# A change to a kernel

A Trainium2 kernel in raw Bass for eight cores. Each change is traced through the code before it is run; then its result is given, and at the end why.

## The inputs

From the reference program:

~~~python
D_MODEL = 1024
BATCH = 4
SEQ = 8192
DEPTH = 1
RET_HEADS = 4
RET_DK = 128
RET_DV = 256
RET_CHUNK = 128
SWA_HEADS = 8
SWA_KV_HEADS = 2
SWA_DH = 64
WINDOW = 128
D_FF = 4 * D_MODEL
EPS = 1e-6
RET_QK = RET_HEADS * RET_DK
RET_V = RET_HEADS * RET_DV
SWA_Q = SWA_HEADS * SWA_DH
SWA_KV = SWA_KV_HEADS * SWA_DH
IN_SPLITS = (RET_QK, RET_QK, RET_V, RET_V, SWA_Q, SWA_KV, SWA_KV, D_MODEL, D_MODEL)
D_IN = sum(IN_SPLITS)
SPLIT_IDX = tuple(int(i) for i in np.cumsum(IN_SPLITS)[:-1])
def setup_inputs(seed: int = 0) -> dict:
    key = jax.random.key(seed)
    ks = jax.random.split(key, 13)
    f32 = jnp.float32
    def dense(k, fan_in, fan_out):
        return jax.random.normal(k, (DEPTH, fan_in, fan_out), f32) * (fan_in ** -0.5)
    def gain(k):
        return 1.0 + 0.02 * jax.random.normal(k, (DEPTH, D_MODEL), f32)
    return {
        "x": jax.random.normal(ks[0], (BATCH, SEQ, D_MODEL), f32),
        "pre_mix_norm": gain(ks[1]),
        "w_in": dense(ks[2], D_MODEL, D_IN),
        "w_ret_out": dense(ks[3], RET_V, D_MODEL),
        "w_swa_out": dense(ks[4], SWA_Q, D_MODEL),
        "w_out": dense(ks[5], D_MODEL, D_MODEL),
        "sinks": 0.5 * jax.random.normal(ks[6], (DEPTH, SWA_HEADS), f32),
        "post_mix_norm": gain(ks[7]),
        "pre_mlp_norm": gain(ks[8]),
        "w_up": dense(ks[9], D_MODEL, D_FF),
        "w_down": dense(ks[10], D_FF, D_MODEL),
        "post_mlp_norm": gain(ks[11]),
    }
~~~

## The kernel

This version passes the check below. Parts that the changes do not touch are left out, as marked.

~~~python
import numpy as np
import ml_dtypes
import concourse.bass as bass
import concourse.mybir as mybir
from concourse.bass_utils import run_bass_kernel_spmd
F32 = mybir.dt.float32
BF16 = mybir.dt.bfloat16
ALU = mybir.AluOpType
AF = mybir.ActivationFunctionType
D = 1024
EPS = 1e-6
NT = 32
NP = 32
NI = NT + NP
NG = NT // 4
NGC = NT // 2
QR, KR, VR, GR, QS, KS, VS = 0, 512, 1024, 2048, 3072, 3584, 3712
def _consts(first_half):
    H = 4
    C = 128
    lg = np.log(1.0 - np.exp2(-5.0 - np.arange(H, dtype=np.float64)))
    i = np.arange(C, dtype=np.float64)
    dk = 128.0 ** -0.5
    diff = i[None, :] - i[:, None]
    DT = np.zeros((C, H, C))
    for h in range(H):
        DT[:, h, :] = np.where(diff >= 0, np.exp(lg[h] * np.where(diff >= 0, diff, 0.0)), 0.0) * dk
    GQ = np.zeros((C, H, C))
    for h in range(H):
        GQ[:, h, :] = np.exp(lg[h] * (i + 1.0))[None, :]
    KD = np.zeros((C, H, C))
    for h in range(H):
        KD[:, h, :] = (np.exp(lg[h] * (C - 1.0 - i)) * dk)[:, None]
    cd = [float(np.exp(lg[h] * C)) for h in range(H)]
    Hq = 8
    slopes = np.exp2(-8.0 / Hq * np.arange(1, Hq + 1, dtype=np.float64))
    E = np.zeros((2, 2, C, 4, C))
    for g in range(2):
        for r in range(4):
            sl = slopes[g * 4 + r]
            dist = i[None, :] - i[:, None]
            E[g, 1, :, r, :] = np.where(dist >= 0, np.exp(-sl * np.where(dist >= 0, dist, 0.0)), 0.0)
            dist = i[None, :] + 128.0 - i[:, None]
            E[g, 0, :, r, :] = np.where(dist < 128, np.exp(-sl * np.where(dist < 128, dist, 0.0)), 0.0)
    E0 = E[:, 0].copy()
    if first_half:
        E0[:] = 0.0
    ident = np.eye(128, dtype=np.float32).astype(ml_dtypes.bfloat16)
    return dict(
        c_dt=DT.reshape(C, 512).astype(np.float32),
        c_gq=GQ.reshape(C, 512).astype(np.float32),
        c_kd=KD.reshape(C, 512).astype(np.float32),
        c_e=np.ascontiguousarray(E.transpose(2, 0, 1, 3, 4)).reshape(C, 4 * 512).astype(np.float32),
        c_e0=np.ascontiguousarray(E0.transpose(1, 0, 2, 3)).reshape(C, 2 * 512).astype(np.float32),
        c_ident=ident,
    ), cd
class Sb:
    def __init__(self, nc):
        self.nc = nc
        self.off = 16384 + 256
        self.n = 0
    def __call__(self, shape, dtype, name):
        nb = 4 if dtype == F32 else 2
        for s in shape[1:]:
# ... lines 65 to 69 left out
        return t
    def ring(self, n, shape, dtype, name):
        return [self(shape, dtype, name) for _ in range(n)]
def build():
    nc = bass.Bass("TRN2", target_bir_lowering=False)
    _, cd = _consts(True)
    Tn = NT * 128
    def din(name, shape, dt=F32):
        return nc.dram_tensor(name, list(shape), dt, kind="ExternalInput").ap()
    x_d = din("x", [Tn, D])
    xp_d = din("xprev", [NP * 128, D])
    w_in_d = din("w_in", [D, 5888])
    w_ro_d = din("w_ret_out", [1024, D])
    w_so_d = din("w_swa_out", [512, D])
    w_o_d = din("w_out", [D, D])
    w_up_d = din("w_up", [D, 4096])
    w_dn_d = din("w_down", [4096, D])
# ... lines 87 to 90 left out
    sinks_d = din("sinks", [1, 8])
    c_dt_d = din("c_dt", [128, 512])
    c_gq_d = din("c_gq", [128, 512])
    c_kd_d = din("c_kd", [128, 512])
    c_e_d = din("c_e", [128, 2048])
    c_e0_d = din("c_e0", [128, 1024])
    c_id_d = din("c_ident", [128, 128], BF16)
    out_d = nc.dram_tensor("out", [Tn, D], F32, kind="ExternalOutput").ap()
    xT_d = nc.dram_tensor("xT_s", [NT, 128, 8 * 128], BF16, kind="Internal").ap()
    retT_d = nc.dram_tensor("retT_s", [NT, 128, 8 * 128], BF16, kind="Internal").ap()
    swaT_d = nc.dram_tensor("swaT_s", [NT, 128, 4 * 128], BF16, kind="Internal").ap()
    sem = nc.alloc_semaphore
    bank = [nc.alloc_psum_tensor("bank%d" % i, [128, 512], F32) for i in range(8)]
    bankh = [b[:].bitcast(BF16) for b in bank]
    sb = Sb(nc)
    ident = sb([128, 128], BF16, "ident")
    epst = sb([128, 1], F32, "eps")
    junk = sb([128, 1024], BF16, "junk")
    base = sb.off
    winA = sb([128, 8, 3840], BF16, "winA")
    gpre = sb([128, D], F32, "gpre")
    c_dt = sb([128, 512], F32, "c_dt")
    c_gq = sb([128, 512], F32, "c_gq")
    c_kd = sb([128, 512], F32, "c_kd")
    c_e = sb([128, 2048], F32, "c_e")
    c_e0 = sb([128, 1024], F32, "c_e0")
    ones64 = sb([128, 64], BF16, "ones64")
    sinkc = sb([128, 512], F32, "sinkc")
    sk8 = sb([128, 8], F32, "sk8")
    S = sb([128, 1024], F32, "S")
    Sbf = sb.ring(2, [128, 1024], BF16, "Sbf")
    xin = sb.ring(4, [128, D], F32, "xin")
    xs = sb.ring(2, [128, D], BF16, "xs")
    xT = sb.ring(3, [128, 8, 128], BF16, "xT")
    qrT = sb.ring(2, [128, 4, 128], BF16, "qrT")
    qdT = sb.ring(2, [128, 4, 128], BF16, "qdT")
    krT = sb.ring(2, [128, 4, 128], BF16, "krT")
    qsT = sb.ring(2, [128, 4, 128], BF16, "qsT")
    ksT = sb.ring(3, [128, 128], BF16, "ksT")
    vs = sb.ring(3, [128, 128], BF16, "vs")
    kdec = sb.ring(2, [128, 512], BF16, "kdec")
    v = sb.ring(2, [128, 1024], BF16, "v")
    sg = sb.ring(2, [128, 1024], F32, "sg")
    PT = sb.ring(2, [128, 4, 128], BF16, "PT")
    on = sb.ring(2, [128, 1024], F32, "on")
    ret = sb.ring(2, [128, 1024], BF16, "ret")
    retT = sb.ring(2, [128, 8, 128], BF16, "retT")
    es = sb.ring(2, [128, 512], F32, "es")
    pT = sb.ring(4, [128, 512], BF16, "pT")
    dn = sb.ring(2, [128, 512], F32, "dn")
    dn2 = sb.ring(2, [128, 512], F32, "dn2")
    swaT = sb.ring(2, [128, 512], BF16, "swaT")
    gst = sb.ring(2, [128, 4, 6], F32, "gnst")
    gmv = sb.ring(2, [128, 4, 2], F32, "gnmv")
    grs = sb.ring(2, [128, 4], F32, "gnrs")
    gnb = sb.ring(2, [128, 4], F32, "gnnb")
    fss = sb.ring(4, [128, 4], F32, "fss")
    frs = sb.ring(4, [128, 4], F32, "frs")
    sb.off = base
    wro = sb([128, 8, 1024], BF16, "wro")
    wso = sb([128, 4, 1024], BF16, "wso")
    wg = sb([128, 8, 2048], BF16, "wg")
    wo = sb([128, 8, 1024], BF16, "wo")
    gpm = sb([128, D], F32, "gpm")
    xTg = sb.ring(2, [128, 8, 512], BF16, "xTg")
# ... lines 156 to 166 left out
    sb.off = base
# ... lines 168 to 176 left out
    cxres = sb.ring(2, [128, D], F32, "cxres")
    cxo = sb.ring(2, [128, D], F32, "cxo")
    css = sb.ring(4, [128, 4], F32, "css")
    crs = sb.ring(4, [128, 4], F32, "crs")
    dss = sb.ring(4, [128, 4], F32, "dss")
    drs = sb.ring(4, [128, 4], F32, "drs")
    ld_const = sem("ld_const")
    ld_sk8 = sem("ld_sk8")
    ld_kr, ld_vr, ld_ksvs, ld_qr, ld_gr, ld_qs = [sem("ld_w_" + n) for n in ("kr", "vr", "ksvs", "qr", "gr", "qs")]
    ld_xin = [sem("ld_xin%d" % i) for i in range(4)]
    po_init = sem("po_init")
    ac_sk8 = sem("ac_sk8")
    ve_sink = sem("ve_sink")
# ... lines 190 to 193 left out
        sem(n) for n in ("ac_qr", "ve_qd", "ve_kr", "ac_qs", "ve_ks", "ve_vs", "ve_kd", "ac_v", "ve_v", "ac_g")]
    pe_rs, ve_pt, pe_ss, ac_es, po_p = sem("pe_rs"), sem("ve_pt"), sem("pe_ss"), sem("ac_es"), sem("po_p")
    pe_o, ve_bs, ve_ba, ac_gr, ve_g1, ve_g2, ac_on, ve_ret = [
        sem(n) for n in ("pe_o", "ve_bs", "ve_ba", "ac_gr", "ve_g1", "ve_g2", "ac_on", "ve_ret")]
    pe_kv, ve_S, ac_sb = sem("pe_kv"), sem("ve_S"), sem("ac_sb")
# ... lines 199 to 212 left out
        sem(n) for n in ("ac_bs", "ve_bsum", "ac_brs", "ve_brc", "ve_xo", "po_xo")]
# ... lines 214 to 220 left out
        sem(n) for n in ("ac_css", "ac_crs", "ve_crc", "ve_cxs", "pe_ctr", "ac_cxT")]
    pe_up, ac_rr, po_u, pe_dn = sem("pe_up"), sem("ac_rr"), sem("po_u"), sem("pe_dn")
    ac_ds, ve_dsum, ac_drs, ve_drc, ve_co, po_co = [
        sem(n) for n in ("ac_ds", "ve_dsum", "ac_drs", "ve_drc", "ve_co", "po_co")]
# ... lines 225 to 237 left out
        e.wait_ge(pe_z, 2 * NT)
        e.wait_ge(ac_brs, NT)
        e.wait_ge(ve_xo, 2 * NT)
        e.wait_ge(po_xo, NT)
        for i in range(2):
            e.wait_ge(st_x1[i], 16 * (NT // 2))
    def pe_first(pe):
        pe.wait_ge(ld_const, 16 * 7)
        pe.wait_ge(po_init, 4)
        def transposes(b, src, done):
            for k in range(8):
                ins = pe.transpose(out=bankh[b][:, k * 128:(k + 1) * 128], in_=src[:, k * 128:(k + 1) * 128],
                                   identity=ident[:])
            ins.then_inc(done, 1)
        def tr(i):
            pe.wait_ge(ve_xs, i + 1)
            if i >= 1:
                pe.wait_ge(ac_xT, i)
            if i - 1 >= NP:
                pe.wait_ge(ve_qd, i - NP)
            transposes(5, xs[i % 2], pe_tr)
        def tok(i, c0, n, b, off, done):
            for k in range(8):
                ins = pe.matmul(bank[b][:, off:off + n], lhsT=xT[i % 3][:, k, :], rhs=winA[:, k, c0:c0 + n],
                                start=(k == 0), stop=(k == 7))
            if done is not None:
                ins.then_inc(done, 1)
# ... lines 265 to 271 left out
        def proj(i):
            c = i - NP
            pe.wait_ge(ac_xT, i + 1)
            if c >= 0:
                pe.wait_ge(ld_qr, 16 * 8)
                if c >= 2:
                    pe.wait_ge(ve_dn, c - 1)
                feat(i, QR, 4, 5, pe_qr)
                if c >= 3:
                    pe.wait_ge(ve_rT, c - 2)
                elif c >= 1:
                    pe.wait_ge(ve_kr, c)
                feat(i, KR, 4, 6, pe_kr)
                pe.wait_ge(ld_qs, 16 * 32)
                pe.wait_ge(ve_vs, c + 1)
                feat(i, QS, 4, 7, pe_qs)
            if c >= -1:
                pe.wait_ge(ld_ksvs, 16 * 8)
                if c >= 0:
                    pe.wait_ge(ac_qs, c + 1)
                feat(i, KS, 1, 7, None)
                tok(i, VS, 128, 7, 128, pe_ksvs)
            pe.wait_ge(ld_kr, 16 * 8)
            if c >= 1:
                pe.wait_ge(ve_pt, c)
            elif i >= 1:
                pe.wait_ge(ve_kd, i)
            tok(i, KR, 512, 0, 0, pe_krt)
            pe.wait_ge(ld_vr, 16 * 8)
            if c >= 1:
                pe.wait_ge(ac_es, 4 * (c - 1) + 1)
            elif i >= 1:
                pe.wait_ge(ac_v, i)
            tok(i, VR, 512, 1, 0, pe_v)
            if c >= 1:
                pe.wait_ge(ac_es, 4 * (c - 1) + 2)
            elif i >= 2:
                pe.wait_ge(ve_S, 4 * (i - 2) + 2)
            elif i == 1:
                pe.wait_ge(ve_v, 1)
            tok(i, VR + 512, 512, 2, 0, pe_v)
            if c >= 0:
                pe.wait_ge(ld_gr, 16 * 8)
                if c >= 1:
                    pe.wait_ge(ac_es, 4 * (c - 1) + 3)
                else:
                    pe.wait_ge(ve_S, 4 * (i - 2) + 4)
                tok(i, GR, 512, 3, 0, pe_g)
                if c >= 1:
                    pe.wait_ge(ac_es, 4 * (c - 1) + 4)
                tok(i, GR + 512, 512, 4, 0, pe_g)
        def scores(c):
            pe.wait_ge(ve_kr, c + 1)
# ... lines 325 to 329 left out
            for h in range(4):
                ins = pe.matmul(bank[0][:, h * 128:(h + 1) * 128], lhsT=krT[c % 2][:, h, :], rhs=qrT[c % 2][:, h, :],
                                start=True, stop=True)
            ins.then_inc(pe_rs, 1)
            pe.wait_ge(ac_qs, c + 1)
            pe.wait_ge(ve_ks, c + 2)
# ... lines 336 to 375 left out
        def kv(i):
            pe.wait_ge(ve_kd, i + 1)
            pe.wait_ge(ac_v, i + 1)
            pe.wait_ge(ve_v, i + 1)
            for h in range(4):
                if h == 0:
                    if i + 1 < NI:
                        pe.wait_ge(ve_v, i + 2)
                    if i >= NP:
                        pe.wait_ge(ac_es, 4 * (i - NP) + 2)
                if h == 2:
                    if i + 1 >= NP and i + 1 < NI:
                        pe.wait_ge(ac_g, 2 * (i + 1 - NP) + 1)
                    if i >= NP:
                        pe.wait_ge(ac_es, 4 * (i - NP) + 3)
                    if i >= 1:
                        pe.wait_ge(ve_S, 4 * (i - 1) + 4)
                ins = pe.matmul(bank[2 + h // 2][:, (h % 2) * 256:(h % 2 + 1) * 256],
                                lhsT=kdec[i % 2][:, h * 128:(h + 1) * 128], rhs=v[i % 2][:, h * 256:(h + 1) * 256],
                                start=True, stop=True)
                if h % 2 == 1:
                    ins.then_inc(pe_kv, 1)
        def swaout(c):
# ... lines 399 to 408 left out
            for g in range(2):
# ... lines 410 to 412 left out
                for blk in range(2):
                    ins = pe.matmul(bank[5][g * 64:(g + 1) * 64, :], lhsT=ones64[:], rhs=pT[g * 2 + blk][:],
                                    start=(blk == 0), stop=(blk == 1))
            ins.then_inc(pe_sw, 1)
        def ret_tr(c):
            pe.wait_ge(ve_ret, c + 1)
            if c + 2 < NT:
                pe.wait_ge(ve_kr, c + 3)
            else:
                pe.wait_ge(ve_rT, c)
            transposes(6, ret[c % 2], pe_rt)
        tr(0)
        proj(0)
        tr(1)
        for i in range(NI):
            c = i - NP
            if c >= 0:
                scores(c)
            if i + 1 < NI:
# ... lines 432 to 438 left out
                if c >= 1:
                    ret_tr(c - 1)
            else:
                kv(i)
        ret_tr(NT - 1)
    def act_first(act):
        act.wait_ge(po_init, 4)
        act.wait_ge(ld_sk8, 16)
        act.activation(out=sk8[:], in_=sk8[:], func=AF.Exp).then_inc(ac_sk8, 1)
        def norm(i):
            act.wait_ge(ld_xin[i % 4], 16 * (i // 4 + 1))
            if i >= 2:
                act.wait_ge(pe_tr, i - 1)
            act.activation(out=xs[i % 2][:], in_=xin[i % 4][:], func=AF.Square,
                           accum_out=fss[i % 4][:, 0:1]).then_inc(ac_ss, 1)
            act.wait_ge(ac_ss, i + 1)
            act.activation(out=frs[i % 4][:, 0:1], in_=fss[i % 4][:, 0:1], func=AF.Sqrt, scale=1.0 / D,
                           bias=epst[:, 0:1]).then_inc(ac_rs, 1)
        def tr(i):
            act.wait_ge(pe_tr, i + 1)
            c = i - NP
            if c >= 3:
                act.wait_ge(pe_g, 2 * (c - 3) + 2)
            elif i >= 3:
                act.wait_ge(pe_v, 2 * (i - 3) + 2)
            if c >= 3:
                act.wait_ge(st_xT[c % 3], 16 * (c // 3))
            act.copy(out=xT[i % 3][:], in_=bankh[5][:, 0:1024].rearrange("p (k t) -> p k t", k=8)).then_inc(ac_xT, 1)
        def proj(i):
            c = i - NP
            if c >= 0:
                act.wait_ge(pe_qr, c + 1)
                if c >= 2:
                    act.wait_ge(pe_rs, c - 1)
                act.copy(out=qrT[c % 2][:].rearrange("p h t -> p (h t)"), in_=bank[5][:]).then_inc(ac_qr, 1)
                act.wait_ge(pe_qs, c + 1)
                if c >= 2:
                    act.wait_ge(pe_ss, 4 * (c - 1))
                act.copy(out=qsT[c % 2][:].rearrange("p h t -> p (h t)"), in_=bank[7][:]).then_inc(ac_qs, 1)
            act.wait_ge(pe_v, 2 * i + 1)
            if i >= 2:
                act.wait_ge(pe_kv, 2 * (i - 1))
            act.copy(out=v[i % 2][:, 0:512], in_=bank[1][:]).then_inc(ac_v, 1)
            if c >= 0:
                for hf in range(2):
                    act.wait_ge(pe_g, 2 * c + hf + 1)
                    if c >= 2:
                        act.wait_ge(ve_ret, c - 1)
                    act.activation(out=sg[c % 2][:, hf * 512:(hf + 1) * 512], in_=bank[3 + hf][:],
                                   func=AF.Silu).then_inc(ac_g, 1)
# ... lines 489 to 494 left out
        def o_gn(c):
# ... lines 496 to 501 left out
            for h in range(4):
                act.activation(out=on[c % 2][:, h * 256:(h + 1) * 256],
                               in_=bank[h // 2][:, (h % 2) * 256:(h % 2 + 1) * 256], func=AF.Identity,
                               bias=gnb[c % 2][:, h:h + 1], scale=grs[c % 2][:, h:h + 1]).then_inc(ac_on, 1)
        def state(i):
            c = i - NP
            act.wait_ge(ve_S, 4 * i + 4)
            if c >= 1:
                act.wait_ge(pe_o, 2 * c)
            act.copy(out=Sbf[(c + 1) % 2][:], in_=S[:]).then_inc(ac_sb, 1)
        norm(0)
        norm(1)
        tr(0)
        proj(0)
        tr(1)
        for i in range(NI):
            c = i - NP
            if i + 2 < NI:
                norm(i + 2)
            if c >= 0:
# ... lines 522 to 530 left out
    def dve_first(dve):
        dve.wait_ge(ac_sk8, 1)
        for g in range(2):
            for r in range(4):
                dve.tensor_copy(out=sinkc[g * 64:(g + 1) * 64, r * 128:(r + 1) * 128],
                                in_=sk8[g * 64:(g + 1) * 64, g * 4 + r:g * 4 + r + 1].to_broadcast([64, 128])
                                ).then_inc(ve_sink, 1)
        dve.wait_ge(ld_const, 16 * 7)
        dve.wait_ge(po_init, 4)
        def norm(i):
            dve.wait_ge(ac_rs, i + 1)
            dve.reciprocal(out=frs[i % 4][:, 1:2], in_=frs[i % 4][:, 0:1]).then_inc(ve_rc, 1)
            dve.wait_ge(ve_rc, i + 1)
            dve.scalar_tensor_tensor(out=xs[i % 2][:], in0=xin[i % 4][:], scalar=frs[i % 4][:, 1:2], in1=gpre[:],
                                     op0=ALU.mult, op1=ALU.mult).then_inc(ve_xs, 1)
        def proj(i):
            c = i - NP
            if c >= 0:
                dve.wait_ge(ac_qr, c + 1)
                if c >= 2:
                    dve.wait_ge(pe_o, 2 * (c - 1))
                dve.tensor_tensor(out=qdT[c % 2][:].rearrange("p h t -> p (h t)"), in0=bank[5][:], in1=c_gq[:],
                                  op=ALU.mult).then_inc(ve_qd, 1)
                dve.wait_ge(pe_kr, c + 1)
                if c >= 2:
                    dve.wait_ge(pe_rs, c - 1)
                dve.tensor_copy(out=krT[c % 2][:].rearrange("p h t -> p (h t)"), in_=bank[6][:]).then_inc(ve_kr, 1)
            if c >= -1:
                dve.wait_ge(pe_ksvs, c + 2)
                if c >= 2:
                    dve.wait_ge(pe_ss, 4 * (c - 1))
                    dve.wait_ge(pe_sw, c - 1)
                dve.tensor_copy(out=ksT[c % 3][:], in_=bank[7][:, 0:128]).then_inc(ve_ks, 1)
                dve.tensor_copy(out=vs[c % 3][:], in_=bank[7][:, 128:256]).then_inc(ve_vs, 1)
            dve.wait_ge(pe_krt, i + 1)
            if i >= 2:
                dve.wait_ge(pe_kv, 2 * (i - 1))
            dve.tensor_tensor(out=kdec[i % 2][:], in0=bank[0][:], in1=c_kd[:], op=ALU.mult).then_inc(ve_kd, 1)
            dve.wait_ge(pe_v, 2 * i + 2)
            dve.tensor_copy(out=v[i % 2][:, 512:1024], in_=bank[2][:]).then_inc(ve_v, 1)
# ... lines 571 to 576 left out
        def o_gn(c):
# ... lines 578 to 585 left out
            dve.wait_ge(ac_gr, c + 1)
            dve.reciprocal(out=rsd[:], in_=rsd[:]).then_inc(ve_g1, 1)
            dve.wait_ge(ve_g1, c + 1)
            dve.wait_ge(ve_ba, 4 * c + 4)
            dve.scalar_tensor_tensor(out=nb[:], in0=mv[:, :, 0], scalar=-1.0, in1=rsd[:], op0=ALU.mult,
                                     op1=ALU.mult).then_inc(ve_g2, 1)
            dve.wait_ge(ac_on, 4 * c + 4)
            dve.wait_ge(ac_g, 2 * c + 2)
            if c >= 2:
                dve.wait_ge(pe_rt, c - 1)
            dve.tensor_tensor(out=ret[c % 2][:], in0=on[c % 2][:], in1=sg[c % 2][:], op=ALU.mult).then_inc(ve_ret, 1)
        def state(i):
            c = i - NP
            for h in range(4):
                dve.wait_ge(pe_kv, 2 * i + h // 2 + 1)
                if i >= 1:
                    dve.wait_ge(ve_S, 4 * (i - 1) + h + 1)
                if c >= 0:
                    dve.wait_ge(ac_sb, c + 1)
                dve.scalar_tensor_tensor(out=S[:, h * 256:(h + 1) * 256], in0=S[:, h * 256:(h + 1) * 256], scalar=cd[h],
                                         in1=bank[2 + h // 2][:, (h % 2) * 256:(h % 2 + 1) * 256], op0=ALU.mult,
                                         op1=ALU.add).then_inc(ve_S, 1)
        def swaout(c):
            dve.wait_ge(pe_sw, c + 1)
            dve.wait_ge(ve_sink, 8)
            if c >= 2:
                dve.wait_ge(ve_sw, c - 1)
            dve.tensor_tensor(out=dn[c % 2][:], in0=bank[5][:], in1=sinkc[:], op=ALU.add).then_inc(ve_dn, 1)
            dve.wait_ge(ve_dn, c + 1)
            dve.reciprocal(out=dn2[c % 2][:], in_=dn[c % 2][:]).then_inc(ve_d2, 1)
            dve.wait_ge(ve_d2, c + 1)
            if c >= 2:
                dve.wait_ge(st_swaT[c % 2], 16 * (c // 2))
            dve.tensor_tensor(out=swaT[c % 2][:], in0=bank[4][:], in1=dn2[c % 2][:], op=ALU.mult).then_inc(ve_sw, 1)
        def ret_tr(c):
            dve.wait_ge(pe_rt, c + 1)
            if c >= 2:
                dve.wait_ge(st_retT[c % 2], 16 * (c // 2))
            dve.tensor_copy(out=retT[c % 2][:], in_=bankh[6][:, 0:1024].rearrange("p (k t) -> p k t", k=8)
                            ).then_inc(ve_rT, 1)
        norm(0)
        norm(1)
        proj(0)
        for i in range(NI):
            c = i - NP
            if i + 2 < NI:
                norm(i + 2)
            if c >= 0:
                scores(c)
# ... lines 635 to 639 left out
            if c >= 0:
                swaout(c)
                if c >= 1:
                    ret_tr(c - 1)
        ret_tr(NT - 1)
    def pool_first(pool):
        pool.memset(epst[:], EPS).then_inc(po_init, 1)
        for (s, c0, c1) in ((ld_kr, 512, 1024), (ld_vr, 1024, 2048), (ld_ksvs, 3584, 3840), (ld_qr, 0, 512),
                            (ld_gr, 2048, 3072)):
            for k in range(8):
                pool.dma_start(out=winA[:, k, c0:c1], in_=w_in_d[k * 128:(k + 1) * 128, c0:c1]).then_inc(s, 16)
        for k in range(8):
            for t4 in range(4):
                pool.dma_start(
                    out=winA[:, k, 3072 + t4 * 128:3072 + (t4 + 1) * 128].rearrange("p (g d) -> p g d", g=2, d=64),
                    in_=w_in_d[k * 128:(k + 1) * 128, 3072:3584].rearrange("p (g t d) -> p t g d", g=2, t=4, d=64)[:, t4]
                ).then_inc(ld_qs, 16)
        pool.memset(ones64[:], 1.0).then_inc(po_init, 1)
        pool.memset(S[:], 0.0).then_inc(po_init, 1)
        pool.memset(Sbf[0][:], 0.0).then_inc(po_init, 1)
        pool.wait_ge(ld_const, 16 * 7)
        for c in range(NT):
            for j in range(4):
                g, blk = divmod(j, 2)
                pool.wait_ge(ac_es, 4 * c + j + 1)
                if c >= 1:
                    pool.wait_ge(pe_sw, c)
                if blk == 0 and c == 0:
                    ec = c_e0[:, g * 512:(g + 1) * 512]
                else:
                    ec = c_e[:, j * 512:(j + 1) * 512]
                pool.tensor_tensor(out=pT[j][:], in0=es[j % 2][:], in1=ec, op=ALU.mult).then_inc(po_p, 1)
    def sp_first(sp):
        for t_, d_ in ((c_dt, c_dt_d), (c_gq, c_gq_d), (c_kd, c_kd_d), (c_e, c_e_d), (c_e0, c_e0_d), (ident, c_id_d)):
            sp.dma_start(out=t_[:], in_=d_[:, :]).then_inc(ld_const, 16)
        sp.dma_start(out=gpre[:], in_=g_pre_d[0:1, :].partition_broadcast(128)).then_inc(ld_const, 16)
        sp.dma_start(out=sk8[:], in_=sinks_d[0:1, :].partition_broadcast(128)).then_inc(ld_sk8, 16)
        def load(i):
            src = xp_d[i * 128:(i + 1) * 128, :] if i < NP else x_d[(i - NP) * 128:(i - NP + 1) * 128, :]
            if i >= 4:
                sp.wait_ge(ve_xs, i - 3)
            sp.dma_start(out=xin[i % 4][:], in_=src).then_inc(ld_xin[i % 4], 16)
        def stores(i):
            c = i - NP
            if c >= 0:
                sp.wait_ge(ve_sw, c + 1)
                sp.dma_start(out=swaT_d[c], in_=swaT[c % 2][:]).then_inc(st_swaT[c % 2], 16)
                sp.wait_ge(ac_xT, i + 1)
                sp.dma_start(out=xT_d[c], in_=xT[i % 3][:].rearrange("p k t -> p (k t)")).then_inc(st_xT[c % 3], 16)
                if c >= 1:
                    sp.wait_ge(ve_rT, c)
                    sp.dma_start(out=retT_d[c - 1], in_=retT[(c - 1) % 2][:].rearrange("p k t -> p (k t)")
                                 ).then_inc(st_retT[(c - 1) % 2], 16)
        for i in range(3):
            load(i)
        for i in range(NI):
            if i >= 1:
                stores(i - 1)
            if i + 3 < NI:
                load(i + 3)
        stores(NI - 1)
        sp.wait_ge(ve_rT, NT)
        c = NT - 1
        sp.dma_start(out=retT_d[c], in_=retT[c % 2][:].rearrange("p k t -> p (k t)")).then_inc(st_retT[c % 2], 16)
# ... lines 704 to 764 left out
        ss, rs = ssr[c % 4], rsr[c % 4]
# ... lines 766 to 772 left out
        ss, rs = ssr[c % 4], rsr[c % 4]
# ... lines 774 to 776 left out
        dve.reciprocal(out=rs[:, 1:2], in_=rs[:, 0:1]).then_inc(rcd, 1)
# ... lines 778 to 781 left out
    def act_second(act):
        after_first(act)
        def merge(g, dt):
            n = 8 * g + dt
            b = 4 * (dt % 2)
            act.wait_ge(pe_gr, n + 1)
            if n >= 2:
                act.wait_ge(ve_t1, n - 1)
            act.activation(out=sgr[dt % 2][:], in_=bank[b + 2][:], func=AF.Sigmoid).then_inc(ac_sgr, 1)
            act.wait_ge(pe_gs, n + 1)
            if n >= 2:
                act.wait_ge(ve_t2, n - 1)
            act.activation(out=sgs[dt % 2][:], in_=bank[b + 3][:], func=AF.Sigmoid).then_inc(ac_sgs, 1)
        def out(g):
            for cc in range(4):
                post_act(act, 4 * g + cc, 2 * cc, 2 * cc + 1, bss, brs, pe_z, ac_bs, ve_bsum, ac_brs)
        for g in range(NG):
            merge(g, 0)
            merge(g, 1)
            if g >= 1:
                out(g - 1)
            for dt in range(2, 8):
                merge(g, dt)
        out(NG - 1)
    def dve_second(dve):
        after_first(dve)
        dve.wait_ge(ld_gpm, 16)
        def merge(g, dt):
            n = 8 * g + dt
            b = 4 * (dt % 2)
            if n >= 2:
                dve.wait_ge(po_m, n - 1)
            dve.wait_ge(pe_yr, n + 1)
            dve.wait_ge(ac_sgr, n + 1)
            dve.tensor_tensor(out=t1[dt % 2][:], in0=bank[b][:], in1=sgr[dt % 2][:], op=ALU.mult).then_inc(ve_t1, 1)
            dve.wait_ge(pe_ys, n + 1)
            dve.wait_ge(ac_sgs, n + 1)
            dve.tensor_tensor(out=t2[dt % 2][:], in0=bank[b + 1][:], in1=sgs[dt % 2][:], op=ALU.mult).then_inc(ve_t2, 1)
        def out(g):
            for cc in range(4):
                c = 4 * g + cc
                if c >= 2:
                    dve.wait_ge(st_x1[c % 2], 16 * (c // 2))
                post_dve(dve, c, 2 * cc, 2 * cc + 1, bss, brs, gpm, xo[c % 2], ac_bs, ve_bsum, ac_brs, ve_brc, ve_xo)
        for g in range(NG):
            merge(g, 0)
            merge(g, 1)
            if g >= 1:
                out(g - 1)
            for dt in range(2, 8):
                merge(g, dt)
        out(NG - 1)
# ... lines 834 to 872 left out
        sp.dma_start(out=gpm[:], in_=g_pm_d[0:1, :].partition_broadcast(128)).then_inc(ld_gpm, 16)
# ... lines 874 to 978 left out
    def dve_third(dve):
        after_second(dve)
        dve.wait_ge(ld_gc, 32)
        def prep(g):
            for cc in range(2):
                c = 2 * g + cc
                dve.wait_ge(ac_crs, c + 1)
                dve.reciprocal(out=crs[c % 4][:, 1:2], in_=crs[c % 4][:, 0:1]).then_inc(ve_crc, 1)
                dve.wait_ge(ve_crc, c + 1)
                dve.scalar_tensor_tensor(out=cxs[c % 2][:], in0=cxin[c % 2][:], scalar=crs[c % 4][:, 1:2], in1=gpl[:],
                                         op0=ALU.mult, op1=ALU.mult).then_inc(ve_cxs, 1)
        prep(0)
        for g in range(NGC):
            if g + 1 < NGC:
                prep(g + 1)
            for cc in range(2):
                c = 2 * g + cc
                if c >= 2:
                    dve.wait_ge(st_out[c % 2], 16 * (c // 2))
                post_dve(dve, c, 4 + 2 * cc, 5 + 2 * cc, dss, drs, gpml, cxo[c % 2], ac_ds, ve_dsum, ac_drs, ve_drc, ve_co)
    def pool_third(pool):
        after_second(pool)
        for q in range(4):
            for k in range(8):
                pool.dma_start(out=wup[:, k, q * 1024:(q + 1) * 1024],
                               in_=w_up_d[k * 128:(k + 1) * 128, q * 1024:(q + 1) * 1024]).then_inc(ld_wup[q], 16)
        for j in range(8):
            pool.dma_start(out=wdn[:, j * 4:(j + 1) * 4, :],
                           in_=w_dn_d[j * 512:(j + 1) * 512, :].rearrange("(j p) c -> p j c", p=128)
                           ).then_inc(ld_wdn[j // 2], 16)
        for g in range(NGC):
            for ft in range(32):
                n = 32 * g + ft
                pool.wait_ge(ac_rr, n + 1)
                if g >= 1 and ft == 0:
                    pool.wait_ge(pe_dn, 4 * g)
                pool.tensor_tensor(out=uT[:, ft, :], in0=rr[n % 2][:], in1=rr[n % 2][:], op=ALU.mult).then_inc(po_u, 1)
            for cc in range(2):
                c = 2 * g + cc
                pool.wait_ge(ve_co, 2 * c + 2)
                pool.wait_ge(ld_cr[c % 2], 16 * (c // 2 + 1))
                pool.tensor_tensor(out=cxo[c % 2][:], in0=cxo[c % 2][:], in1=cxres[c % 2][:],
                                   op=ALU.add).then_inc(po_co, 1)
    def sp_third(sp):
        after_second(sp)
        sp.dma_start(out=gpl[:], in_=g_pl_d[0:1, :].partition_broadcast(128)).then_inc(ld_gc, 16)
        sp.dma_start(out=gpml[:], in_=g_pml_d[0:1, :].partition_broadcast(128)).then_inc(ld_gc, 16)
        def cx_load(c):
            if c >= 2:
                sp.wait_ge(ve_cxs, c - 1)
            sp.dma_start(out=cxin[c % 2][:], in_=out_d[c * 128:(c + 1) * 128, :]).then_inc(ld_cx[c % 2], 16)
        def cr_load(c):
            if c >= 2:
                sp.wait_ge(po_co, c - 1)
            sp.dma_start(out=cxres[c % 2][:], in_=out_d[c * 128:(c + 1) * 128, :]).then_inc(ld_cr[c % 2], 16)
        cx_load(0)
        cx_load(1)
        for g in range(NGC):
            if g + 1 < NGC:
                cx_load(2 * g + 2)
                cx_load(2 * g + 3)
            cr_load(2 * g)
            cr_load(2 * g + 1)
            for cc in range(2):
                c = 2 * g + cc
                sp.wait_ge(po_co, c + 1)
                sp.wait_ge(ld_cx[c % 2], 16 * (c // 2 + 1))
                sp.dma_start(out=out_d[c * 128:(c + 1) * 128, :], in_=cxo[c % 2][:]).then_inc(st_out[c % 2], 16)
        for i in range(2):
            sp.wait_ge(st_out[i], 16 * (NT // 2))
    with nc.Block() as block:
        @block.tensor
        def _(pe):
            pe_first(pe)
            pe_second(pe)
            pe_third(pe)
        @block.scalar
        def _(act):
            act_first(act)
            act_second(act)
            act_third(act)
        @block.vector
        def _(dve):
            dve_first(dve)
            dve_second(dve)
            dve_third(dve)
        @block.gpsimd
        def _(pool):
            pool_first(pool)
            pool_second(pool)
            pool_third(pool)
        @block.sync
        def _(sp):
            sp_first(sp)
            sp_second(sp)
            sp_third(sp)
    return nc
_W_KEYS = ("w_in", "w_ret_out", "w_swa_out", "w_out", "w_up", "w_down", "pre_mix_norm", "post_mix_norm",
           "pre_mlp_norm", "post_mlp_norm", "sinks")
def make_in_maps(inputs, ncores):
    x = np.asarray(inputs["x"], dtype=np.float32)
    B, Tseq, _ = x.shape
    per_seq = Tseq // (NT * 128)
    assert B * per_seq == ncores
    w = {}
    for k in _W_KEYS:
        a = np.asarray(inputs[k], dtype=np.float32)
        w[k] = np.ascontiguousarray(a[0] if a.ndim == 3 else a.reshape(1, -1))
    cfirst, _ = _consts(True)
    cother, _ = _consts(False)
    maps = []
    for c in range(ncores):
        b, h = divmod(c, per_seq)
        t0 = h * NT * 128
        m = dict(w)
        m["x"] = np.ascontiguousarray(x[b, t0:t0 + NT * 128])
        if h == 0:
            m["xprev"] = np.zeros((NP * 128, D), np.float32)
        else:
            m["xprev"] = np.ascontiguousarray(x[b, t0 - NP * 128:t0])
        m.update(cfirst if h == 0 else cother)
        maps.append(m)
    return maps
def kernel(x, pre_mix_norm, w_in, w_ret_out, w_swa_out, w_out, sinks, post_mix_norm, pre_mlp_norm, w_up, w_down,
           post_mlp_norm):
    inputs = dict(x=x, pre_mix_norm=pre_mix_norm, w_in=w_in, w_ret_out=w_ret_out, w_swa_out=w_swa_out, w_out=w_out,
# ... lines 1105 to 1118 left out
~~~

## The check

Each version is built for the chip and then run in the instruction-level simulator with its race detector on. The run must end, and the outputs must be finite and agree with the reference within bounds. A version can fail by a data race, a semaphore race, a deadlock, NaN or inf, wrong values, a read of memory that it has not written, or a refusal by the build. The simulator fills memory that was never written with NaN and refuses most reads of bytes that still belong to an earlier tile.

## Change 1, to the kernel above

~~~diff
--- before.py
+++ after.py
@@ -10,7 +10,9 @@
 D = 1024
 EPS = 1e-6
 NT = 32
-NP = 32
+NP = 1
+NX = 31
+NGX = (NX + 3) // 4
 NI = NT + NP
 NG = NT // 4
 NGC = NT // 2
@@ -45,6 +47,8 @@
     E0 = E[:, 0].copy()
     if first_half:
         E0[:] = 0.0
+    j = np.arange(NX * C, dtype=np.float64)
+    PD = np.exp(lg[None, :] * (NX * C - 1.0 - j)[:, None]) * dk
     ident = np.eye(128, dtype=np.float32).astype(ml_dtypes.bfloat16)
     return dict(
         c_dt=DT.reshape(C, 512).astype(np.float32),
@@ -53,6 +57,7 @@
         c_e=np.ascontiguousarray(E.transpose(2, 0, 1, 3, 4)).reshape(C, 4 * 512).astype(np.float32),
         c_e0=np.ascontiguousarray(E0.transpose(1, 0, 2, 3)).reshape(C, 2 * 512).astype(np.float32),
         c_ident=ident,
+        c_pd=np.ascontiguousarray(PD.reshape(NX, C, H).transpose(1, 0, 2)).reshape(C, NX * H).astype(np.float32),
     ), cd
 class Sb:
     def __init__(self, nc):
@@ -77,7 +82,7 @@
     def din(name, shape, dt=F32):
         return nc.dram_tensor(name, list(shape), dt, kind="ExternalInput").ap()
     x_d = din("x", [Tn, D])
-    xp_d = din("xprev", [NP * 128, D])
+    xp_d = din("xprev", [(NX + NP) * 128, D])
     w_in_d = din("w_in", [D, 5888])
     w_ro_d = din("w_ret_out", [1024, D])
     w_so_d = din("w_swa_out", [512, D])
@@ -94,6 +99,8 @@
     c_kd_d = din("c_kd", [128, 512])
     c_e_d = din("c_e", [128, 2048])
     c_e0_d = din("c_e0", [128, 1024])
+    gT_d = din("pre_mix_norm_T", [128, 8])
+    c_pd_d = din("c_pd", [128, NX * 4])
     c_id_d = din("c_ident", [128, 128], BF16)
     out_d = nc.dram_tensor("out", [Tn, D], F32, kind="ExternalOutput").ap()
     xT_d = nc.dram_tensor("xT_s", [NT, 128, 8 * 128], BF16, kind="Internal").ap()
@@ -117,11 +124,11 @@
     ones64 = sb([128, 64], BF16, "ones64")
     sinkc = sb([128, 512], F32, "sinkc")
     sk8 = sb([128, 8], F32, "sk8")
-    S = sb([128, 1024], F32, "S")
-    Sbf = sb.ring(2, [128, 1024], BF16, "Sbf")
     xin = sb.ring(4, [128, D], F32, "xin")
     xs = sb.ring(2, [128, D], BF16, "xs")
     xT = sb.ring(3, [128, 8, 128], BF16, "xT")
+    S = sb([128, 1024], F32, "S")
+    shared = sb.off
     qrT = sb.ring(2, [128, 4, 128], BF16, "qrT")
     qdT = sb.ring(2, [128, 4, 128], BF16, "qdT")
     krT = sb.ring(2, [128, 4, 128], BF16, "krT")
@@ -146,6 +153,19 @@
     gnb = sb.ring(2, [128, 4], F32, "gnnb")
     fss = sb.ring(4, [128, 4], F32, "fss")
     frs = sb.ring(4, [128, 4], F32, "frs")
+    Sbf = sb.ring(2, [128, 1024], BF16, "Sbf")
+    sb.off = shared
+    nt = sb([128, 8, 512], F32, "nt")
+    xb = sb.ring(6, [128, 2, D], BF16, "xb")
+    wk = sb([128, 8, 512], BF16, "wk")
+    pxT = sb.ring(2, [128, 8, 128], BF16, "pxT")
+    pkd = sb.ring(8, [128, 512], BF16, "pkd")
+    wkf = sb([128, 8, 512], F32, "wkf")
+    sb.off -= 16384
+    ntb = sb([128, 8, 512], BF16, "ntb")
+    gT = sb([128, 8], F32, "gT")
+    c_pd = sb([128, NX * 4], F32, "c_pd")
+    pss = sb.ring(4, [128, 8], F32, "pss")
     sb.off = base
     wro = sb([128, 8, 1024], BF16, "wro")
     wso = sb([128, 4, 1024], BF16, "wso")
@@ -180,6 +200,12 @@
     crs = sb.ring(4, [128, 4], F32, "crs")
     dss = sb.ring(4, [128, 4], F32, "dss")
     drs = sb.ring(4, [128, 4], F32, "drs")
+    ld_ident, ld_gT, ld_wkf = sem("ld_ident"), sem("ld_gT"), sem("ld_wkf")
+    ld_xp = [sem("ld_xp%d" % i) for i in range(6)]
+    ve_wk, pe_ptr, ac_pxT, ac_pss, ve_pms, ve_pr2, ve_prd = [
+        sem(n) for n in ("ve_wk", "pe_ptr", "ac_pxT", "ac_pss", "ve_pms", "ve_pr2", "ve_prd")]
+    pe_pk, ve_pkd, pe_pn, ve_pn, ac_nb, pe_pS, ve_S0 = [
+        sem(n) for n in ("pe_pk", "ve_pkd", "pe_pn", "ve_pn", "ac_nb", "pe_pS", "ve_S0")]
     ld_const = sem("ld_const")
     ld_sk8 = sem("ld_sk8")
     ld_kr, ld_vr, ld_ksvs, ld_qr, ld_gr, ld_qs = [sem("ld_w_" + n) for n in ("kr", "vr", "ksvs", "qr", "gr", "qs")]
@@ -241,9 +267,162 @@
         e.wait_ge(po_xo, NT)
         for i in range(2):
             e.wait_ge(st_x1[i], 16 * (NT // 2))
+    def pe_prefix(pe):
+        pe.wait_ge(ld_ident, 16)
+        def tr(i):
+            pe.wait_ge(ld_xp[i // 2 % 6], 16 * (i // 12 + 1))
+            if i >= 2:
+                pe.wait_ge(ac_pxT, i - 1)
+            for k in range(8):
+                ins = pe.transpose(out=bankh[i % 2][:, k * 128:(k + 1) * 128],
+                                   in_=xb[i // 2 % 6][:, i % 2, k * 128:(k + 1) * 128], identity=ident[:])
+            ins.then_inc(pe_ptr, 1)
+        def keys(i):
+            pe.wait_ge(ac_pxT, i + 1)
+            if i == 0:
+                pe.wait_ge(ve_wk, 8)
+            if i >= 2:
+                pe.wait_ge(ve_pkd, i - 1)
+            for k in range(8):
+                ins = pe.matmul(bank[2 + i % 2][:], lhsT=pxT[i % 2][:, k, :], rhs=wk[:, k, :],
+                                start=(k == 0), stop=(k == 7))
+            ins.then_inc(pe_pk, 1)
+        def outer(gi, ft):
+            n = 8 * gi + ft
+            pe.wait_ge(ve_pkd, min(4 * gi + 4, NX))
+            if n >= 4:
+                pe.wait_ge(ve_pn, n - 3)
+            for i in range(4 * gi, min(4 * gi + 4, NX)):
+                ins = pe.matmul(bank[4 + n % 4][:], lhsT=xb[i // 2 % 6][:, i % 2, ft * 128:(ft + 1) * 128],
+                                rhs=pkd[i % 8][:], start=(i == 4 * gi), stop=(i == min(4 * gi + 3, NX - 1)))
+            ins.then_inc(pe_pn, 1)
+        tr(0)
+        tr(1)
+        for i in range(NX):
+            keys(i)
+            if i + 2 < NX:
+                tr(i + 2)
+            if i >= 4:
+                outer(i // 4 - 1, 2 * (i % 4))
+                outer(i // 4 - 1, 2 * (i % 4) + 1)
+        done = 8 * (NX // 4 - 1) + 2 * (NX % 4)
+        for n in range(done, 8 * NGX):
+            outer(n // 8, n % 8)
+        pe.wait_ge(ld_vr, 16 * 8)
+        pe.wait_ge(ve_pkd, NX)
+        for ft in range(8):
+            pe.wait_ge(ac_nb, ft + 1)
+            for h in range(4):
+                ins = pe.matmul(bank[h][:, 0:256], lhsT=ntb[:, ft, h * 128:(h + 1) * 128],
+                                rhs=winA[:, ft, VR + h * 256:VR + (h + 1) * 256], start=(ft == 0), stop=(ft == 7))
+        ins.then_inc(pe_pS, 1)
+    def act_prefix(act):
+        for i in range(NX):
+            act.wait_ge(ld_xp[i // 2 % 6], 16 * (i // 12 + 1))
+            if i >= 1:
+                act.wait_ge(ac_pss, i)
+            if i >= 4:
+                act.wait_ge(ve_prd, i - 3)
+            act.activation(out=junk[:], in_=xb[i // 2 % 6][:, i % 2, :], func=AF.Square,
+                           accum_out=pss[i % 4][:, 0:1]).then_inc(ac_pss, 1)
+            act.wait_ge(pe_ptr, i + 1)
+            if i >= 2:
+                act.wait_ge(pe_pk, i - 1)
+            act.copy(out=pxT[i % 2][:], in_=bankh[i % 2][:, 0:1024].rearrange("p (k t) -> p k t", k=8)
+                     ).then_inc(ac_pxT, 1)
+        for ft in range(8):
+            act.wait_ge(ve_pn, 8 * (NGX - 1) + ft + 1)
+            act.activation(out=ntb[:, ft, :], in_=nt[:, ft, :], func=AF.Copy, scale=gT[:, ft:ft + 1]).then_inc(ac_nb, 1)
+    def dve_prefix(dve):
+        dve.wait_ge(ld_wkf, 16 * 8)
+        dve.wait_ge(ld_gT, 32)
+        for k in range(8):
+            dve.tensor_scalar(out=wk[:, k, :], in0=wkf[:, k, :], scalar1=gT[:, k:k + 1], scalar2=None,
+                              op0=ALU.mult).then_inc(ve_wk, 1)
+        def keys(i):
+            ss = pss[i % 4]
+            dve.wait_ge(ac_pss, i + 1)
+            if i >= 4:
+                dve.wait_ge(ve_pkd, i - 3)
+            dve.tensor_scalar(out=ss[:, 1:2], in0=ss[:, 0:1], scalar1=1.0 / D, scalar2=EPS, op0=ALU.mult,
+                              op1=ALU.add).then_inc(ve_pms, 1)
+            dve.wait_ge(ve_pms, i + 1)
+            dve.reciprocal(out=ss[:, 2:3], in_=ss[:, 1:2]).then_inc(ve_pr2, 1)
+            dve.wait_ge(ve_pr2, i + 1)
+            dve.tensor_scalar(out=ss[:, 4:8], in0=c_pd[:, 4 * i:4 * i + 4], scalar1=ss[:, 2:3], scalar2=None,
+                              op0=ALU.mult).then_inc(ve_prd, 1)
+            dve.wait_ge(ve_prd, i + 1)
+            dve.wait_ge(pe_pk, i + 1)
+            if i >= 8:
+                dve.wait_ge(pe_pn, 8 * (i // 4 - 1))
+            dve.tensor_tensor(out=pkd[i % 8][:].rearrange("p (h d) -> p h d", h=4),
+                              in0=bank[2 + i % 2][:].rearrange("p (h d) -> p h d", h=4),
+                              in1=ss[:, 4:8].unsqueeze(2).to_broadcast([128, 4, 128]), op=ALU.mult).then_inc(ve_pkd, 1)
+        def outer(gi, ft):
+            n = 8 * gi + ft
+            dve.wait_ge(pe_pn, n + 1)
+            if gi == 0:
+                dve.tensor_copy(out=nt[:, ft, :], in_=bank[4 + n % 4][:]).then_inc(ve_pn, 1)
+            else:
+                dve.wait_ge(ve_pn, n - 7)
+                dve.tensor_tensor(out=nt[:, ft, :], in0=bank[4 + n % 4][:], in1=nt[:, ft, :], op=ALU.add
+                                  ).then_inc(ve_pn, 1)
+        for i in range(NX):
+            keys(i)
+            if i >= 4:
+                outer(i // 4 - 1, 2 * (i % 4))
+                outer(i // 4 - 1, 2 * (i % 4) + 1)
+        done = 8 * (NX // 4 - 1) + 2 * (NX % 4)
+        for n in range(done, 8 * NGX):
+            outer(n // 8, n % 8)
+        dve.wait_ge(pe_pS, 1)
+        for h in range(4):
+            dve.tensor_copy(out=S[:, h * 256:(h + 1) * 256], in_=bank[h][:, 0:256]).then_inc(ve_S0, 1)
+    def pool_prefix(pool):
+        pool.memset(epst[:], EPS).then_inc(po_init, 1)
+        def load(p):
+            if p >= 6:
+                pool.wait_ge(pe_pn, 8 * ((p - 6) // 2 + 1))
+                pool.wait_ge(pe_ptr, min(2 * (p - 6) + 2, NX))
+                pool.wait_ge(ac_pss, min(2 * (p - 6) + 2, NX))
+            n = min(2, NX - 2 * p)
+            pool.dma_start(out=xb[p % 6][:, 0:n, :],
+                           in_=xp_d[p * 256:p * 256 + n * 128, :].rearrange("(c p) d -> p c d", p=128)
+                           ).then_inc(ld_xp[p % 6], 16)
+        def weights(w, c0, c1):
+            for k in range(8):
+                pool.dma_start(out=winA[:, k, c0:c1], in_=w_in_d[k * 128:(k + 1) * 128, c0:c1]).then_inc(w, 16)
+        for p in range(6):
+            load(p)
+        weights(ld_vr, 1024, 2048)
+        load(6)
+        weights(ld_kr, 512, 1024)
+        load(7)
+        weights(ld_ksvs, 3584, 3840)
+        load(8)
+        weights(ld_qr, 0, 512)
+        load(9)
+        for k in range(8):
+            for t4 in range(4):
+                pool.dma_start(
+                    out=winA[:, k, 3072 + t4 * 128:3072 + (t4 + 1) * 128].rearrange("p (g d) -> p g d", g=2, d=64),
+                    in_=w_in_d[k * 128:(k + 1) * 128, 3072:3584].rearrange("p (g t d) -> p t g d", g=2, t=4, d=64)[:, t4]
+                ).then_inc(ld_qs, 16)
+            if k == 3:
+                load(10)
+        load(11)
+        weights(ld_gr, 2048, 3072)
+        for p in range(12, (NX + 1) // 2):
+            load(p)
+    def sp_prefix(sp):
+        sp.dma_start(out=ident[:], in_=c_id_d[:, :]).then_inc(ld_ident, 16)
+        sp.dma_start(out=gT[:], in_=gT_d[:, :]).then_inc(ld_gT, 16)
+        sp.dma_start(out=c_pd[:], in_=c_pd_d[:, :]).then_inc(ld_gT, 16)
+        for k in range(8):
+            sp.dma_start(out=wkf[:, k, :], in_=w_in_d[k * 128:(k + 1) * 128, KR:KR + 512]).then_inc(ld_wkf, 16)
     def pe_first(pe):
-        pe.wait_ge(ld_const, 16 * 7)
-        pe.wait_ge(po_init, 4)
+        pe.wait_ge(ld_const, 16 * 6)
+        pe.wait_ge(po_init, 2)
         def transposes(b, src, done):
             for k in range(8):
                 ins = pe.transpose(out=bankh[b][:, k * 128:(k + 1) * 128], in_=src[:, k * 128:(k + 1) * 128],
@@ -314,8 +493,6 @@
                 pe.wait_ge(ld_gr, 16 * 8)
                 if c >= 1:
                     pe.wait_ge(ac_es, 4 * (c - 1) + 3)
-                else:
-                    pe.wait_ge(ve_S, 4 * (i - 2) + 4)
                 tok(i, GR, 512, 3, 0, pe_g)
                 if c >= 1:
                     pe.wait_ge(ac_es, 4 * (c - 1) + 4)
@@ -442,7 +619,7 @@
                 kv(i)
         ret_tr(NT - 1)
     def act_first(act):
-        act.wait_ge(po_init, 4)
+        act.wait_ge(po_init, 2)
         act.wait_ge(ld_sk8, 16)
         act.activation(out=sk8[:], in_=sk8[:], func=AF.Exp).then_inc(ac_sk8, 1)
         def norm(i):
@@ -535,8 +712,8 @@
                 dve.tensor_copy(out=sinkc[g * 64:(g + 1) * 64, r * 128:(r + 1) * 128],
                                 in_=sk8[g * 64:(g + 1) * 64, g * 4 + r:g * 4 + r + 1].to_broadcast([64, 128])
                                 ).then_inc(ve_sink, 1)
-        dve.wait_ge(ld_const, 16 * 7)
-        dve.wait_ge(po_init, 4)
+        dve.wait_ge(ld_const, 16 * 6)
+        dve.wait_ge(po_init, 2)
         def norm(i):
             dve.wait_ge(ac_rs, i + 1)
             dve.reciprocal(out=frs[i % 4][:, 1:2], in_=frs[i % 4][:, 0:1]).then_inc(ve_rc, 1)
@@ -600,6 +777,8 @@
                 dve.wait_ge(pe_kv, 2 * i + h // 2 + 1)
                 if i >= 1:
                     dve.wait_ge(ve_S, 4 * (i - 1) + h + 1)
+                else:
+                    dve.wait_ge(ve_S0, h + 1)
                 if c >= 0:
                     dve.wait_ge(ac_sb, c + 1)
                 dve.scalar_tensor_tensor(out=S[:, h * 256:(h + 1) * 256], in0=S[:, h * 256:(h + 1) * 256], scalar=cd[h],
@@ -643,21 +822,8 @@
                     ret_tr(c - 1)
         ret_tr(NT - 1)
     def pool_first(pool):
-        pool.memset(epst[:], EPS).then_inc(po_init, 1)
-        for (s, c0, c1) in ((ld_kr, 512, 1024), (ld_vr, 1024, 2048), (ld_ksvs, 3584, 3840), (ld_qr, 0, 512),
-                            (ld_gr, 2048, 3072)):
-            for k in range(8):
-                pool.dma_start(out=winA[:, k, c0:c1], in_=w_in_d[k * 128:(k + 1) * 128, c0:c1]).then_inc(s, 16)
-        for k in range(8):
-            for t4 in range(4):
-                pool.dma_start(
-                    out=winA[:, k, 3072 + t4 * 128:3072 + (t4 + 1) * 128].rearrange("p (g d) -> p g d", g=2, d=64),
-                    in_=w_in_d[k * 128:(k + 1) * 128, 3072:3584].rearrange("p (g t d) -> p t g d", g=2, t=4, d=64)[:, t4]
-                ).then_inc(ld_qs, 16)
         pool.memset(ones64[:], 1.0).then_inc(po_init, 1)
-        pool.memset(S[:], 0.0).then_inc(po_init, 1)
-        pool.memset(Sbf[0][:], 0.0).then_inc(po_init, 1)
-        pool.wait_ge(ld_const, 16 * 7)
+        pool.wait_ge(ld_const, 16 * 6)
         for c in range(NT):
             for j in range(4):
                 g, blk = divmod(j, 2)
@@ -670,12 +836,12 @@
                     ec = c_e[:, j * 512:(j + 1) * 512]
                 pool.tensor_tensor(out=pT[j][:], in0=es[j % 2][:], in1=ec, op=ALU.mult).then_inc(po_p, 1)
     def sp_first(sp):
-        for t_, d_ in ((c_dt, c_dt_d), (c_gq, c_gq_d), (c_kd, c_kd_d), (c_e, c_e_d), (c_e0, c_e0_d), (ident, c_id_d)):
+        for t_, d_ in ((c_dt, c_dt_d), (c_gq, c_gq_d), (c_kd, c_kd_d), (c_e, c_e_d), (c_e0, c_e0_d)):
             sp.dma_start(out=t_[:], in_=d_[:, :]).then_inc(ld_const, 16)
         sp.dma_start(out=gpre[:], in_=g_pre_d[0:1, :].partition_broadcast(128)).then_inc(ld_const, 16)
         sp.dma_start(out=sk8[:], in_=sinks_d[0:1, :].partition_broadcast(128)).then_inc(ld_sk8, 16)
         def load(i):
-            src = xp_d[i * 128:(i + 1) * 128, :] if i < NP else x_d[(i - NP) * 128:(i - NP + 1) * 128, :]
+            src = xp_d[(NX + i) * 128:(NX + i + 1) * 128, :] if i < NP else x_d[(i - NP) * 128:(i - NP + 1) * 128, :]
             if i >= 4:
                 sp.wait_ge(ve_xs, i - 3)
             sp.dma_start(out=xin[i % 4][:], in_=src).then_inc(ld_xin[i % 4], 16)
@@ -1049,26 +1215,31 @@
     with nc.Block() as block:
         @block.tensor
         def _(pe):
+            pe_prefix(pe)
             pe_first(pe)
             pe_second(pe)
             pe_third(pe)
         @block.scalar
         def _(act):
+            act_prefix(act)
             act_first(act)
             act_second(act)
             act_third(act)
         @block.vector
         def _(dve):
+            dve_prefix(dve)
             dve_first(dve)
             dve_second(dve)
             dve_third(dve)
         @block.gpsimd
         def _(pool):
+            pool_prefix(pool)
             pool_first(pool)
             pool_second(pool)
             pool_third(pool)
         @block.sync
         def _(sp):
+            sp_prefix(sp)
             sp_first(sp)
             sp_second(sp)
             sp_third(sp)
@@ -1084,6 +1255,7 @@
     for k in _W_KEYS:
         a = np.asarray(inputs[k], dtype=np.float32)
         w[k] = np.ascontiguousarray(a[0] if a.ndim == 3 else a.reshape(1, -1))
+    w["pre_mix_norm_T"] = np.ascontiguousarray(w["pre_mix_norm"].reshape(8, 128).T)
     cfirst, _ = _consts(True)
     cother, _ = _consts(False)
     maps = []
@@ -1093,9 +1265,9 @@
         m = dict(w)
         m["x"] = np.ascontiguousarray(x[b, t0:t0 + NT * 128])
         if h == 0:
-            m["xprev"] = np.zeros((NP * 128, D), np.float32)
+            m["xprev"] = np.zeros(((NX + NP) * 128, D), np.float32)
         else:
-            m["xprev"] = np.ascontiguousarray(x[b, t0 - NP * 128:t0])
+            m["xprev"] = np.ascontiguousarray(x[b, t0 - (NX + NP) * 128:t0])
         m.update(cfirst if h == 0 else cother)
         maps.append(m)
     return maps
~~~

### Trace

1. The diff, in order.
- Constants: `NP` 32 to 1, `NX = 31`, `NGX = 8`, so `NI = 33`; new host table `c_pd` [128,124].
- DRAM: `xprev` keeps 32×128 rows; inputs `pre_mix_norm_T` and `c_pd` are added, and `make_in_maps` feeds both.
- SBUF: `S` moves ahead of a mark `shared`, and `Sbf` moves behind `frs`. From `shared` a second layout begins: `nt`, `xb`×6, `wk`, `pxT`×2, `pkd`×8, `wkf`, then `sb.off -= 16384`, then `ntb`, `gT`, `c_pd`, `pss`×4.
- Semaphores: 17 new names plus the ring `ld_xp`.
- Prefix functions for all five engines, using banks 0-7; they run before the `*_first` functions.
- First phase: `ld_const` drops from 7 to 6 loads, `po_init` from 4 to 2; a `ve_S` wait in PE `proj` goes, a `ve_S0` wait comes into DVE `state`. The memsets of `S` and `Sbf[0]` and the weight loads leave `pool_first`. `load` adds `NX` to the `xprev` row.

2. Counts. `ld_const`: five table loads plus `gpre` make 6, and the waits say `16 * 6`. `po_init`: `epst` and `ones64` make 2, and the waits say 2. `ident` is now covered by `ld_ident`, which PE waits for first. These agree.

3. The prefix layout, in bytes per partition relative to `shared`. (Part of `Sb.__call__` is left out; every size here is a multiple of 16, and the running offset is taken as the sum of sizes.)
- `nt` 8×512×4 = 16384: 0-16384.
- `xb` 6×4096 = 24576: 16384-40960.
- `wk` 8192: 40960-49152.
- `pxT` 4096: 49152-53248.
- `pkd` 8192: 53248-61440.
- `wkf` 8×512×4 = 16384: 61440-77824.
- After `sb.off -= 16384` the offset is 61440 again.
- `ntb` 8×512×2 = 8192: 61440-69632.
- `gT` 32: 69632-69664.
- `c_pd` 496: 69664-70160.
- `pss` 4×32 = 128: 70160-70288.
The rewind takes back all of `wkf`, but `ntb` fills only half of it. `gT`, `c_pd` and `pss` therefore lie inside `wkf`. Row k=4 of `wkf` spans 61440+8192 = 69632 to 71680, which contains all three. Padding of the allocator would have to turn 8192 into 16384 to prevent this.

4. Does anything order the accesses to that row? `sp_prefix` issues `gT[:]` with `ld_gT`, `c_pd[:]` with `ld_gT`, then `wkf[:, k, :]` for k=0..7 with `ld_wkf`. There is no wait between them. At k=4 the DMA writes 2048 bytes over those of `gT` and `c_pd`. All are on the SP queue, but the Trainium skill's DMA page states that two DMAs through the same engine are not ordered and that only the completion semaphore gives order. So these are write-write pairs with no order, on every schedule.

5. Do the consumers order it? DVE waits `ld_wkf, 16 * 8` and `ld_gT, 32`, both after the fact; these order its reads after all the writes but not the writes among themselves. After them `gT` holds either gains or a slice of `w_in`, and `wkf` row 4 has the converse damage, so the values are spoiled as well.

6. `pss` as a second instance. ACT at i=0 waits only `ld_xp[0] >= 16`, then writes `pss[0][:, 0:1]` at 70160. This is not ordered with the DMA of `wkf[:, 4, :]` (no `ld_wkf` wait on ACT) nor with the DVE read of `wkf[:, 4, :]` for `wk`. For i=1..3 the same holds; the first wait back on DVE is `ve_prd` at i=4. So a cross-engine race on the same row exists too, whatever is made of two DMAs of one queue.

7. `ntb` over `wkf` rows 0-3: was this reuse covered? ACT writes `ntb` after `ve_pn >= 57`, and DVE adds to `ve_pn` only after all of its `wk` products. That intended overlay is ordered.

8. Space. Below `base`: 16640 + 256 + about 32 + 2048, near 18976. Then `winA` 61440, `gpre` 4096, three 2048 tables, `c_e` 8192, `c_e0` 4096, `ones64` 128, `sinkc` 2048, `sk8` 32, `xin` 16384, `xs` 4096, `xT` 6144, `S` 4096: 116896. `shared` is near 135900, and the highest end is near 213700, under 229376. It fits.

9. Operands. `xb` is loaded from F32 DRAM by Pool, and the skill allows a cast in that queue. PSUM reads by DVE take one PSUM input each, and Pool touches no PSUM. `pss` at i=0 feeds DVE after `ac_pss`. No refusal is visible.

10. Deadlock in the Pool order? `load(6)` waits `pe_pn >= 8`, that is `outer(0, *)`, issued while i=4..7; PE needs `tr(9)` by then, pair 4, loaded in the first six. `load(7)` waits 8 too, and `load(8)` waits 16, reached at i=11, with `tr(13)` from pair 6 already queued. The last, `load(15)`, has n = 1 and waits `8 * 5`. Each is satisfiable.

11. `Sbf[0]` without its memset: ACT `state(0)` has c = -1 and writes `Sbf[0]` before c=0 uses it. The bytes 61376-65472 overlap `ntb`, but `state(0)` waits `ve_S >= 4`, DVE's update waits `ve_S0`, and that follows `pe_pS`, after every `ntb` read. Closed.

12. `kdec` and `v` lie over `nt`: ACT's `v` write waits `pe_v`, which PE raises only after its `ac_nb >= 8` wait, and DVE writes `kdec` after `pe_pS`, which needs `ac_nb >= 8`. `fss` and `frs` lie over `pkd[7]`, whose last PE read precedes the `ve_pn` values ACT waits for. These hold. Parts of `scores` and `o_gn` are left out and bear no weight here.

13. Weighing. The overlap of `gT`, `c_pd` and `pss` with `wkf` row 4 is certain and met at the first DMAs of the program. The unordered writes should be reported as a data race before the spoiled key weights could reach an output, which would otherwise give wrong values. The forecast is a data race.

Verdict before the run: it fails with a data race (chance of passing: 3 in 100).

### Result

The version failed with a data race.

~~~text
RaceCondition: Single-core race (core 0)
WRITE(wkf_99_142) without proper synchronization with prior op WRITE(gT_101_144) that updates ld_gT to 16, but this WRITE only waited on ld_gT >= 0. Both are SDMA packets (numbered per (queue, engine) ring, over the whole run, in the order their producers registered them): prior is packets on HWDGE queue of SP (qSPDynamicHW) engines 0,1,2,3,4,5,6,7,8,9,10,11,12,13,14,15 (#1 on engine 0); current is packets on HWDGE queue of SP (qSPDynamicHW) engines 0,1,2,3,4,5,6,7,8,9,10,11,12,13,14,15 (#7 on engine 0): same ring (engine 0), but no packet from #1 up to (not including) #7 carries DMB or WB, an [cut]
Prior Instruction I-29598 :  SP DMACopy out=[dt.float32@gT_101_144_set:[[8, 128], [1, 8]]] in=[dt.float32@pre_mix_norm_T_set:[[8, 128], [1, 8]]] queue=qSPDynamicHW mode=Copy oob_is_err=True cce_op=AluOpType.bypass single_packet=False ant_dge_precooked=True  update:S[ld_gT]+=16
Current Instruction I-29604 :  SP DMACopy out=[dt.float32@wkf_99_142_set+2048:[[4096, 128], [1, 512]]] in=[dt.float32@w_in_set+3015168:[[5888, 128], [1, 512]]] queue=qSPDynamicHW mode=Copy oob_is_err=True cce_op=AluOpType.bypass single_packet=False ant_dge_precooked=True  update:S[ld_wkf]+=16
~~~

## Trying a fix

Steps 3 and 4 found this: the message names `gT` (`ld_gT`) as prior write and `wkf`, offset +2048, as current, that is row k=4. Its tail is cut. Skipping the other 8192 bytes after `ntb` also frees `c_pd` and `pss` (step 6) and moves nothing else.

~~~diff
--- before.py
+++ after.py
@@ -164,4 +164,5 @@
     sb.off -= 16384
     ntb = sb([128, 8, 512], BF16, "ntb")
+    sb.off += 8192
     gT = sb([128, 8], F32, "gT")
     c_pd = sb([128, NX * 4], F32, "c_pd")
~~~

`gT`, `c_pd` and `pss` now start at 77824 past `shared`, behind `wkf`, and end at 78480, near 214400 in all, under 229376. No first-phase tile reaches them, and `ntb` keeps its ordered place over rows 0 to 3. The wait counts stay. The remaining risk is a fault hidden until now, in the first-phase overlays or in left-out lines whose waits depended on 32 prefix tiles; a pass is likely. Chance of passing: 87 in 100.

The patched version failed with a data race.

~~~text
RaceCondition: Single-core race (core 0)
WRITE(frs_75_118) without proper synchronization with prior op READ(ntb_100_143) which is PE instruction #745, but this WRITE is only synchronized with PE instructions through #744.
Prior Instruction I-1213 :  PE Matmult out=[dt.float32@bank0_set:[[512, 128], [1, 256]]] in=[dt.bfloat16@winA_3_46_set+1024:[[30720, 128], [1, 256]], dt.bfloat16@ntb_100_143_set:[[4096, 128], [1, 128]]] start_tensor_calc=True stop_tensor_calc=False tile_size=(128, 128) tile_position=(0, 0) 
Current Instruction I-19402 : ACT Activation out=[dt.float32@frs_75_118_set:[[4, 128], [1, 1]]] in=[dt.float32@fss_71_114_set:[[4, 128], [1, 1]], dt.float32@eps_1_44_set:[[1, 128], [1, 1]], 0.0009765625, 0] func=ActivationFunctionType.Sqrt  update:S[ac_rs]++1
Prior Instruction Traceback:
  File
~~~

### A second try, on top of the first

The first fault is gone; another that it hid now shows. `frs`, written by ACT's `norm` with `ac_rs`, overlaps `ntb`, which PE instruction #745, a matmul of `pe_prefix` into `bank0`, still reads. The traceback is cut. Steps 3 and 12 summed exact sizes. If, as is likely, the left-out allocator lines round to 32 bytes, `grs`, `gnb`, `fss` and `frs` grow, `fss` ends at 61440 and `frs` fills 61440-61568, the start of `ntb`. Change 1's overlay sets this off: ACT leaves `act_prefix` after signalling `ac_nb`, without waiting for `pe_pS`, and `norm(0)` needs only loads, `po_init` and its own counts. A repair can order ACT's first phase after the last `ntb` read. A `pe_pS` wait ending `act_prefix` does so whatever the padding; DVE already waits for it before leaving its prefix.

~~~diff
--- before.py
+++ after.py
@@ -335,4 +335,5 @@
             act.wait_ge(ve_pn, 8 * (NGX - 1) + ft + 1)
             act.activation(out=ntb[:, ft, :], in_=nt[:, ft, :], func=AF.Copy, scale=gT[:, ft:ft + 1]).then_inc(ac_nb, 1)
+        act.wait_ge(pe_pS, 1)
     def dve_prefix(dve):
         dve.wait_ge(ld_wkf, 16 * 8)
~~~

`pe_pS` rises to 1 on the last prefix matmul, which follows every read of `ntb`, `pkd` and `xb` in PE order, so all first-phase ACT writes come after them. No deadlock arises: PE needs only `ac_nb >= 8`, `ld_vr` and `ve_pkd` there, all available before the new wait. Pool and SP write into the overlay only after ACT or DVE progress. A hidden fault in left-out lines remains the risk. Chance of passing: 88 in 100.

The patched version passed the check.

The check passes and bears out an overlap of `frs` with `ntb` that nothing ordered; it does not show the 32-byte rounding, a guess at left-out lines. The patched version was not run on a chip. The patch cures the fault, but also holds back ACT's `Exp` and first `Square`, whose outputs that reckoning puts outside `ntb`. A wait ahead of the `Sqrt` would keep that overlap. With the rounding, the first try's "end at 78480" becomes 78496.

## Why change 1 failed

Two rules decide. By the Trainium skill's DMA page, the writes of two DMAs are not ordered by sharing an engine and a queue; a wait on the first one's completion semaphore orders them. And engines run independently, so a write over bytes another engine reads needs a wait that cannot pass before the read is done: on the reader's count or on one raised after it, not on the count that started the reader. Before the change `gT`, `wkf` and `ntb` did not exist, and `frs` shared no bytes with a tile in use.

A chip would be harmed too (not run): whichever load lands last, either the `gT` gains or row 4 of the raw key weights is overwritten before DVE reads both.

The trace in hindsight. The forecast was right for the first fault. Step 3 decided it with the byte sum that puts `gT` in row 4 of `wkf`; step 4 named the exact pair reported. Step 5's spoiled values were not run.

Step 6 is false for i=3: "For i=1..3 the same holds". ACT's `pxT` copy at i=2 waits `pe_pk >= 1`, and PE's first key matmul waits `ve_wk, 8`, which follows DVE's reads of all of `wkf`. Only the `pss` writes of i=0 to 2 are unordered with that row.

Step 12 is false for `frs`: "`fss` and `frs` lie over `pkd[7]`". The sum of exact sizes puts both rings at 61248-61376, but the first try's run showed `frs` on `ntb`. Step 3's assumption, "the running offset is taken as the sum of sizes", does not hold, and the wait on `ve_pn` that step 12 relies on says nothing of the later `ntb` reads. Step 11's conclusion for `Sbf[0]` survives the shift, since its wait covers every `ntb` read. The patched version has ACT wait for `pe_pS` and so needs no exact offsets there.

To carry over. When an allocator offset is rewound to overlay a buffer, add up in bytes, with the allocator's rounding, whether the new buffers stay within the intended overlay, and check each one that falls on an old buffer for a wait on that buffer's last use, even between two DMAs of one queue. Where the rounding is unknown, trust no boundary that a few bytes would move.
